# A change to a kernel

A Trainium2 kernel in Tile for eight cores. Each change is traced through the code before it is run; then its result is given, and at the end why.

## The inputs

From the reference program:

~~~python
D_MODEL = 1024
BATCH = 1
SEQ = 2048
DEPTH = 1
CTX_LEN = 256
GRID_W = 64
D_INNER = 2 * D_MODEL
W_POOL = D_INNER // 2
W_SSD = D_INNER - W_POOL
POOL_WINDOWS = (2, 4, 8, 16)
N_POOL_GROUPS = len(POOL_WINDOWS)
POOL_GROUP_W = W_POOL // N_POOL_GROUPS
SSD_HEADDIM = 64
SSD_HEADS = W_SSD // SSD_HEADDIM
SSD_GROUPS = 4
SSD_HEADS_PER_GROUP = SSD_HEADS // SSD_GROUPS
D_STATE = 128
D_CONV = 4
CONV_LEFT = D_CONV // 2
CHUNK = 128
N_DIR = 2
GN = SSD_GROUPS * D_STATE
CONV_DIM = W_SSD + 2 * GN
OFF_POOL_Z = W_POOL
OFF_SSD_Z = 2 * W_POOL
OFF_XBC = 2 * W_POOL + W_SSD
OFF_DT = OFF_XBC + CONV_DIM
PROJ_DIM = OFF_DT + N_DIR * SSD_HEADS
EPS = 1e-6
kernel_name = "hybrid_pool_ssd_prefix_dit_block"
_first_inputs = setup_float32
_narrow_inputs = setup_float32
~~~

The reference program's inputs, by name, type and shape, before any split over the cores:

~~~text
x: bfloat16 [1, 2048, 1024]
c: bfloat16 [1, 1024]
ctx: bfloat16 [1, 256, 1024]
c_ctx: bfloat16 [1024]
norm_w: bfloat16 [1, 1024]
w_ada: bfloat16 [1, 1024, 3072]
b_ada: bfloat16 [1, 3072]
w_in: bfloat16 [1, 1024, 5152]
conv_w: bfloat16 [1, 4, 2048]
conv_b: bfloat16 [1, 2048]
a_log: bfloat16 [1, 2, 16]
dt_bias: bfloat16 [1, 2, 16]
d_skip: bfloat16 [1, 16]
ssd_norm_w: bfloat16 [1, 1024]
pool_w: bfloat16 [1, 4, 256, 256]
pool_scale: bfloat16 [1, 1024]
w_out: bfloat16 [1, 2048, 1024]
final_norm_w: bfloat16 [1024]
~~~

## The kernel

This version passes the check below. Parts that the changes do not touch are left out, as marked.

~~~python
import ml_dtypes
import numpy as np
from concourse import bass, mybir
from concourse.libnrt import PhysicalAddress, get_dma_mask_from_physical, logical_to_physical_core_id
BF = mybir.dt.bfloat16
F32 = mybir.dt.float32
AF = mybir.ActivationFunctionType
OP = mybir.AluOpType
G8 = [list(range(8))]
ALL = ("core_a", "core_b", "hbm")
GRP = ("core_a", "core_b")
EPS = 1e-6
def input_shard_spec():
    return {
        "ctx": (None, ALL, None),
        "w_ada": (None, None, ALL),
        "b_ada": (None, ALL),
        "a_log": (None, None, GRP),
        "dt_bias": (None, None, GRP),
        "d_skip": (None, GRP),
        "pool_w": (None, GRP, None, "hbm"),
        "pool_scale": (None, ALL),
    }
# ... lines 24 to 30 left out
    def box(n, w):
        m = np.zeros((n, n))
        for t in range(n):
            lo, hi = max(t - w // 2, 0), min(t + w - w // 2, n)
            m[lo:hi, t] = 1.0 / (hi - lo)
        return m
# ... lines 37 to 47 left out
def kernel(tc, ins, outs):
    nc = tc.nc
    out = outs[0]
    V, S, P, T = nc.vector, nc.scalar, nc.gpsimd, nc.tensor
# ... lines 52 to 63 left out
    with contextlib.ExitStack() as es:
        big = es.enter_context(tc.tile_pool(name="big", bufs=1))
        sb = es.enter_context(tc.tile_pool(name="sb", bufs=1))
        dr = es.enter_context(tc.tile_pool(name="dr", bufs=1, space=bass.MemoryType.DRAM))
        ps = es.enter_context(tc.tile_pool(name="ps", bufs=1, space=bass.MemoryType.PSUM))
        def mm_ps(name="mm"):
            return ps.tile([128, 512], F32, name=name, tag="mm", bufs=4)
        def tr_ps(name="tr", dt=BF, n=1024):
            return ps.tile([128, n], dt, name=name, tag="tr", bufs=2)
        def sm_ps(name="sm"):
            return ps.tile([128, 512], F32, name=name, tag="sm", bufs=2)
        xc = big.tile([32, 1024], BF, name="xc", offset=130144)
        nc.sync.dma_start(out=xc[:], in_=ins["ctx"][0])
        cb = sb.tile([128, 384], BF, name="cb")
        nc.sync.dma_start(out=cb[:], in_=cb_d[:])
        warm = sb.tile([1, 8], F32, name="warm")
        V.memset(warm[:], 0.0)
        S.activation(warm[:], warm[:], AF.Silu)
        rows1 = big.tile([24, 128], BF, name="rows1", offset=147552)
        rowsb = big.tile([3, 128], BF, name="rowsb", offset=142432)
# ... lines 84 to 87 left out
        xi = [big.tile([128, 1024], BF, name=f"xi{q}", offset=52800 + 2048 * q) for q in range(2)]
        for q in range(2):
            nc.sync.dma_start(out=xi[q][:], in_=x_in[0, bass.ds(pid * 128 + q * 1024, 128), :])
        wada = big.tile([128, 8, 384], BF, name="wada", offset=124000)
# ... lines 92 to 94 left out
        cf = big.tile([128, 384], F32, name="cf", offset=144480)
        wu = big.tile([128, 8, 256], BF, name="wu", offset=115808)
        wx = big.tile([128, 8, 256], BF, name="wx", offset=66560)
        wb = big.tile([128, 8, 128], BF, name="wb", offset=70656)
        wdz = big.tile([128, 8, 264], BF, name="wdz", offset=72704)
        wc = big.tile([128, 8, 128], BF, name="wc", offset=76928)
        wz = big.tile([128, 8, 128], BF, name="wz", offset=78976)
        S.dma_start(out=wx[:], in_=w_k[:, :, bass.ds(g * 256 + 3072, 256)])
        S.dma_start(out=wb[:], in_=w_k[:, :, bass.ds(g * 128 + 4096, 128)])
        dtb_in = sb.tile([1, 8], BF, name="dtb_in")
        nc.sync.dma_start(out=dtb_in[:], in_=ins["dt_bias"][:].rearrange("a d h -> a (d h)"))
        al_in = sb.tile([128, 8], BF, name="al_in")
        nc.sync.dma_start(out=al_in[:], in_=ins["a_log"][:].rearrange("a d h -> (a d h)").partition_broadcast(128))
        dsk_in = sb.tile([128, 4], BF, name="dsk_in")
        nc.sync.dma_start(out=dsk_in[:], in_=ins["d_skip"][0].partition_broadcast(128))
        hmask = sb.tile([128, 2], F32, name="hmask")
        nc.sync.dma_start(out=hmask[:], in_=half_d[bass.ds(half * 128, 128), :])
        nc.sync.dma_start(out=cf[:], in_=cf_d[:])
        wdt32 = big.tile([128, 8, 32], BF, name="wdt32", offset=147040)
        rows2 = big.tile([21, 128], BF, name="rows2", offset=147808)
# ... lines 115 to 119 left out
        P.dma_start(out=rows2[8:12, :], in_=cw[:, bass.ds(g * 128 + 1024, 128)])
        P.dma_start(out=rows2[12:16, :], in_=cw[:, bass.ds(g * 128 + 1536, 128)])
# ... lines 122 to 130 left out
        P.dma_start(out=rows2[20:21, :], in_=ins["pool_scale"][:])
        nwr = sb.tile([128, 256], BF, name="nwr")
# ... lines 133 to 135 left out
        cbr = sb.tile([128, 256], BF, name="cbr")
        V.memset(cbr[:], 0.0)
        P.dma_start(out=cbr[0:1, :], in_=cbias[bass.ds(g * 256, 256)].rearrange("(j p) -> j p", j=1))
        wlin = sb.tile([128, 2, 128], BF, name="wlin")
        ptab = sb.tile([128, 384], BF, name="ptab")
        ones_f = big.tile([128, 128], F32, name="ones_f", offset=146016)
        P.memset(ones_f[:], 1.0)
        ones_b = sb.tile([128, 128], BF, name="ones_b")
        P.memset(ones_b[:], 1.0)
        with tc.manual_schedule(engines={mybir.EngineType.DVE}):
            t1 = tr_ps("t1")
            T.transpose(t1[:, 0:24], rows1[:], ident[0:24, 0:24])
            ss = sb.tile([128, 3], F32, name="ss")
            rs = sb.tile([128, 3], F32, name="rs")
            V.memset(ss[:], 1.0)
            junk = [big.tile([128, 1024], BF, name=f"junk{q}", offset=o) for q, o in ((0, 63040), (1, 140384))]
# ... lines 152 to 155 left out
            cols1 = sb.tile([128, 24], F32, name="cols1")
            V.tensor_copy(cols1[:], t1[:, 0:24])
            silc = sb.tile([128, 2, 8], BF, name="silc")
# ... lines 159 to 169 left out
            hms = big.tile([128, 9, 8, 132], BF, name="hms", offset=148576)
            hcT = big.tile([128, 8, 32], BF, name="hcT", offset=65088)
            xn = [big.tile([128, 1024], BF, name=f"xn{q}", offset=56896 + 2048 * q) for q in range(3)]
            def rsqrt(dst, x, n=2):
                np_, w = x.shape[0], x.shape[1]
                uid[0] += 1
                hx = sb.tile([128, w], F32, name=f"rq_h{uid[0]}", tag=f"rq_h{w}", bufs=2)
                y = sb.tile([128, w], F32, name=f"rq_y{uid[0]}", tag=f"rq_y{w}", bufs=2)
                t = sb.tile([128, w], F32, name=f"rq_t{uid[0]}", tag=f"rq_t{w}", bufs=2)
# ... lines 179 to 200 left out
            colsb = sb.tile([128, 3], F32, name="colsb")
            V.tensor_copy(colsb[:], t3[:, 0:3])
            modo = sb.tile([128, 3, 2], F32, name="modo")
# ... lines 204 to 241 left out
        modv = sb.tile([128, 24, 2], F32, name="modv")
        hmA = big.tile([128, 8, 8, 132], BF, name="hmA", offset=0)
        hmB = big.tile([128, 8, 8, 132], BF, name="hmB", offset=16896)
        hmc = big.tile([128, 8, 8, 32], BF, name="hmc", offset=132192)
# ... lines 246 to 276 left out
        wo = big.tile([128, 16, 1024], BF, name="wo", offset=33792)
        wo_d = ins["w_out"][0].rearrange("(k p) c -> p k c", p=128)
        def other_half():
            P.tensor_copy(hms[:, 8, 0, 131:132], wz[:, 7, 0:1])
            with tc.collective(replica_groups=G8, shared_outs=[hmB[:]], sems=1, stream="in2") as cc:
# ... lines 282 to 287 left out
                cc.wait_inc(cc.sems[0], i3, acquire=[hmB[:]])
            P.tensor_copy(wo[:, 0:16:2, 0:1], hms[:, 8:9, 0, 131:132].broadcast_to([128, 8, 1]))
            for j in range(8):
                nc.sync.dma_start(out=wo[:, j * 2 : j * 2 + 2, :], in_=wo_d[:, j * 2 : j * 2 + 2, :])
        with tc.manual_schedule(engines={mybir.EngineType.DVE, mybir.EngineType.PE, mybir.EngineType.Activation, mybir.EngineType.Pool}):
            sh_b = sb.tile([128, 8, 2], BF, name="sh_b")
            V.tensor_copy(sh_b[:], modv[:, 0:8, :])
            A = sb.tile([128, 2, 8], F32, name="A")
# ... lines 296 to 301 left out
            wctx = big.tile([128, 8, 384], BF, name="wctx", offset=81024)
            wdtc = big.tile([128, 8, 8], BF, name="wdtc", offset=148064)
            wlat = big.tile([128, 8, 904], BF, name="wlat", offset=101344)
# ... lines 305 to 313 left out
            bcol = sb.tile([128, 5, 2], F32, name="bcol")
            def bias_col(js):
                bp = sm_ps("bp")
                for n, j in enumerate(js):
                    for k in range(8):
                        T.matmul(
                            bp[:, 2 * n : 2 * n + 2],
                            wsrc[j][:, k, woff[j] : woff[j] + 128],
                            sh_b[:, k, :],
                            start=(k == 0),
                            stop=(k == 7),
                        )
                V.tensor_copy(bcol[:, js[0] : js[-1] + 1, :], bp[:, 0 : 2 * len(js)])
            bias_col([0, 1, 2])
            grow = sb.tile([128, 1024], BF, name="grow")
            dgs = []
            for k in range(8):
                dg = big.tile([128, 128], BF, name=f"dg{k}", offset=140384 + 256 * k)
                P.tensor_scalar(dg[:], ident, modv[:, 16 + k, 0:1], None, OP.mult)
                dgs.append(dg)
            hmn = big.tile([128, 8, 256], BF, name="hmn", offset=136288)
# ... lines 335 to 345 left out
            brow_zs = big.tile([128, 264], BF, name="brow_zs", offset=142944)
            V.memset(brow_zs[:], 0.0)
            V.tensor_copy(brow_zs[0:1, 8:264], brow_ps[0:1, 16:272])
            dtrow = sb.tile([1, 2, 8], F32, name="dtrow")
# ... lines 350 to 356 left out
            uT = [big.tile([128, 1027], BF, name=f"uT{t}", offset=87296 + 2080 * t) for t in range(4)]
            uTc = [big.tile([128, 259], BF, name=f"uTc{t}", offset=95616 + 544 * t) for t in range(3)]
# ... lines 359 to 374 left out
            for kk in range(2):
                gp = mm_ps("gp")
                for k in range(4):
                    T.matmul(gp[:, k * 128 : k * 128 + 128], ones_b[:], dgs[kk * 4 + k][:], start=True, stop=True)
                S.copy(grow[:, kk * 512 : kk * 512 + 512], gp[:])
            dtb_ps = sm_ps("dtb_ps")
            T.matmul(dtb_ps[:, 0:16], ones_f[0:1, :], dtrow[:].rearrange("p c m -> p (c m)"), start=True, stop=True)
            dtb = sb.tile([128, 2, 8], F32, name="dtb")
            V.tensor_copy(dtb[:], dtb_ps[:, 0:16])
            hal = sb.tile([128, 8, 4], BF, name="hal")
# ... lines 385 to 393 left out
            cols2 = sb.tile([128, 21], F32, name="cols2")
            V.tensor_copy(cols2[:], t2[:, 0:21])
            diag = big.tile([128, 16, 128], BF, name="diag", offset=97248)
# ... lines 397 to 403 left out
            diagd = sb.tile([128, 4, 128], BF, name="diagd")
            dsk = sb.tile([128, 4], F32, name="dsk")
            V.tensor_copy(dsk[:], dsk_in[:])
            mneg = sb.tile([128, 256], BF, name="mneg")
            V.tensor_scalar(mneg[:], cb[:, 128:384], 1e30, -1e30, OP.mult, OP.add)
            a8 = sb.tile([128, 8], F32, name="a8")
            dtv = sb.tile([128, 10, 8], F32, name="dtv")
            zs = sb.tile([128, 8, 256], BF, name="zs")
# ... lines 412 to 434 left out
            def project(q, t):
                pl = mm_ps("pl")
                for k in range(8):
                    T.matmul(
                        pl[:],
                        wlat[:, k, ccols[t] : ccols[t] + 128],
                        hmA[:, 4 * q : 4 * q + 4, k, 0:128],
                        start=(k == 0),
                        stop=(k == 7),
                    )
                return q, t, pl
            def evac(qtp):
                q, t, pl = qtp
                dst = uT[t][:, 2 + 512 * q : 514 + 512 * q]
                if t == 3 or t == 2:
                    S.activation(dst, pl[:], AF.Identity, bias=bcol[:, t, 0:1])
                else:
                    V.tensor_scalar(dst, pl[:], bcol[:, t, 0:1], None, OP.add)
            pls = [project(0, 2), project(0, 3), project(0, 0)]
            dta = sb.tile([128, 10, 8], F32, name="dta")
            e_ = sb.tile([128, 10, 8], F32, name="e_")
            lg = sb.tile([128, 10, 8], F32, name="lg")
            po = sb.tile([128, 10, 8], F32, name="po")
            mk = sb.tile([128, 10, 8], mybir.dt.uint32, name="mk")
            dt = sb.tile([128, 10, 8], F32, name="dt")
            adt = sb.tile([128, 10, 8], F32, name="adt")
# ... lines 461 to 473 left out
            lnd = sb.tile([128, 8, 8], F32, name="lnd")
            acl = sb.tile([128, 8, 8], F32, name="acl")
# ... lines 476 to 482 left out
            ac = sb.tile([128, 20, 8], F32, name="ac")
# ... lines 484 to 489 left out
            acT_ps = ps.tile([128, 512], F32, name="acT_ps", tag="sm", bufs=2)
            T.transpose(acT_ps[0:64, 0:128], ac[:, 2:10, :].rearrange("p c m -> p (c m)"), cf[:, 0:128])
            acT = sb.tile([64, 128], F32, name="acT")
            V.tensor_copy(acT[:], acT_ps[0:64, 0:128])
            eaT = big.tile([64, 128], BF, name="eaT", offset=148192)
            S.activation(eaT[:], acT[:], AF.Exp)
            ea_d = dr.tile([64, 128], BF, name="ea_d")
            nc.sync.dma_start(out=ea_d[:], in_=eaT[:])
            ac_d = dr.tile([64, 128], F32, name="ac_d")
# ... lines 499 to 501 left out
            dcy = sb.tile([128, 10, 8], F32, name="dcy")
            S.activation(dcy[:], tot, AF.Exp)
            tmp = sb.tile([128, 10, 8], F32, name="tmp")
            wst = sb.tile([128, 10, 8], F32, name="wst")
# ... lines 506 to 509 left out
            tots = sb.tile([128, 8, 8], F32, name="tots")
            V.tensor_copy(tots[:, :, 0:4], tot[:, 9:1:-1, 0:4])
            V.tensor_copy(tots[:, :, 4:8], tot[:, 2:10, 4:8])
            aft = sb.tile([128, 9, 8], F32, name="aft")
# ... lines 514 to 517 left out
            wend = sb.tile([128, 8, 8], F32, name="wend")
# ... lines 519 to 540 left out
            SC = [big.tile([128, 2, 8, 128], BF, name=f"SC{i}", offset=sc_o[i]) for i in range(8)]
            ar_o = [132192, 136288, 140384, 144480, 148576, 87296, 91392, 132192]
            segs = {}
            def decay(i, after=None):
                AR = big.tile([128, 8, 128], F32, name=f"AR{i}", offset=ar_o[i])
# ... lines 546 to 556 left out
            def decay_mask(i):
                AR = segs[i]
                av = AR[:].rearrange("p (d h) l -> p d h l", d=2)
                V.tensor_tensor(
                    av,
                    av,
                    mneg[:].rearrange("p (d l) -> p d l", d=2).unsqueeze(2).broadcast_to([128, 2, 4, 128]),
                    OP.add,
                )
            def decay_bias(i):
                AR = segs[i]
                P.tensor_tensor(AR[:], AR[:], acl[:, i, :].unsqueeze(2).broadcast_to([128, 8, 128]), OP.add)
                biased.add(i)
            biased = set()
            def decay_exp(i):
                if i in biased:
                    S.activation(SC[i][:, 0], segs[i][:], AF.Exp)
                    return
                for m in range(8):
                    S.activation(SC[i][:, 0, m, :], segs[i][:, m, :], AF.Exp, bias=acl[:, i, m : m + 1])
            for i in (3, 4, 0, 1, 2):
                decay(i)
            zp = sb.tile([128, 2048], BF, name="zp")
            def nat(a, n):
                return half * (2 * n) + n * a if a < 2 else (1 - half) * (2 * n) + n * (a - 2)
            def zp_block(a):
                src = hmA if a < 2 else hmB
                pz = mm_ps("pzp")
                for k in range(8):
                    T.matmul(
                        pz[:],
                        wlat[:, k, 776:904],
                        src[:, 4 * (a % 2) : 4 * (a % 2) + 4, k, 0:128],
                        start=(k == 0),
                        stop=(k == 7),
                    )
                S.activation(zp[:, bass.ds(nat(a, 512), 512)], pz[:], AF.Identity, bias=bcol[:, 4, 0:1])
            for j in range(7, 12):
                P.tensor_tensor(wo[:, j, :], wo[:, j, :], grow[:], OP.mult)
            def wo_gate(j):
                V.tensor_tensor(wo[:, j, :], wo[:, j, :], grow[:], OP.mult)
            BT = sb.tile([128, 10, 128], BF, name="BT")
            CT = sb.tile([128, 8, 128], BF, name="CT")
            xt = sb.tile([128, 10, 256], BF, name="xt")
            Bt = sb.tile([128, 10, 128], BF, name="Bt")
            def conv_ch(t, src, o, n, dst):
                pv = mm_ps("pv")
                for k in range(4):
                    T.matmul(pv[:, 0:n], diag[:, t * 4 + k, :], src[:, o + k : o + k + n], start=(k == 0), stop=(k == 3))
                S.activation(dst, pv[:, 0:n], AF.Silu, bias=cbcol[t])
            def conv_tok(src, o, i):
                pv = mm_ps("pvt")
                for t in range(2):
                    for k in range(4):
                        T.matmul(
                            pv[:, t * 128 : t * 128 + 128],
                            src[t][:, o + k : o + k + 128],
                            diag[:, t * 4 + k, :],
                            start=(k == 0),
                            stop=False,
                        )
                    T.matmul(
                        pv[:, t * 128 : t * 128 + 128],
                        ones_b[:],
                        cbr[:, t * 128 : t * 128 + 128],
                        start=False,
                        stop=True,
                    )
                S.activation(xt[:, i, :], pv[:, 0:256], AF.Silu)
            hctx = sb.tile([128, 512], F32, name="hctx")
            def weigh(eng, dst, i, w):
                eng.tensor_tensor(
                    dst.rearrange("p (d h c) -> p d h c", d=2, h=4),
                    xt[:, i, :].rearrange("p (h c) -> p h c", h=4).unsqueeze(1).broadcast_to([128, 2, 4, 64]),
                    w.rearrange("p (d h) -> p d h", d=2).unsqueeze(3).broadcast_to([128, 2, 4, 64]),
                    OP.mult,
                )
            xw = [
                big.tile([128, 512], BF, name=f"xw{i}", offset=(160864 + 1024 * i if i < 2 else 152672 + 1024 * (i - 2)))
                for i in range(10)
            ]
            def bcast8(ap):
                return ap.unsqueeze(2).broadcast_to([128, 8, 64])
            def v8(ap):
                return ap.rearrange("p (m c) -> p m c", m=8)
            def bt_rows(i0, n):
                tb = tr_ps("tb")
                for i in range(n):
                    T.transpose(tb[:, i * 128 : i * 128 + 128], BT[:, i0 + i, :], ident)
                S.copy(Bt[:, i0 : i0 + n, :], tb[:, 0 : n * 128])
            def ctx_state(s_):
                pst = sm_ps("pst")
                T.matmul(pst[:, 0:256], Bt[:, s_, :], xw[s_][:, 0:256], start=True, stop=True)
                T.matmul(pst[:, 256:512], Bt[:, 1 - s_, :], xw[1 - s_][:, 256:512], start=True, stop=True)
                if s_ == 0:
                    V.tensor_copy(hctx[:], pst[:])
                else:
                    V.tensor_tensor(v8(hctx[:]), v8(hctx[:]), bcast8(dcx[:]), OP.mult)
                    V.tensor_tensor(hctx[:], hctx[:], pst[:], OP.add)
            dcx = sb.tile([128, 8], F32, name="dcx")
            V.tensor_copy(dcx[:, 0:4], dcy[:, 1, 0:4])
            V.tensor_copy(dcx[:, 4:8], dcy[:, 0, 4:8])
            wsel = sb.tile([128, 8, 4], F32, name="wsel")
            asel = sb.tile([128, 4], F32, name="asel")
            V.tensor_copy(wsel[:], wend[:, :, bass.ds(half * 4, 4)])
            V.tensor_copy(asel[:], aft[:, 8, bass.ds(half * 4, 4)])
            xes = []
            def end_weigh(i):
                xe = big.tile([128, 256], BF, name=f"xe{i}", offset=162912 + 512 * (i % 4))
                V.tensor_tensor(
                    xe[:].rearrange("p (h c) -> p h c", h=4),
                    xt[:, 2 + i, :].rearrange("p (h c) -> p h c", h=4),
                    wsel[:, i, :].unsqueeze(2).broadcast_to([128, 4, 64]),
                    OP.mult,
                )
                xes.append(xe)
            def end_state(i):
                T.matmul(zend[:, 0:256], Bt[:, 2 + i, :], xes[i][:], start=(i == 0), stop=(i == 7))
            conv_ch(2, uTc[2], 0, 256, BT[:, 0:2, :])
            for i in range(2):
                conv_tok(uTc, i * 128, i)
                weigh(V, xw[i][:], i, wst[:, i, :])
            conv_ch(2, uT[2], 0, 512, BT[:, 2:6, :])
            bt_rows(0, 2)
            conv_ch(2, uT[2], 512, 512, BT[:, 6:10, :])
            ctx_state(0)
            conv_ch(3, uT[3], 0, 512, CT[:, 0:4, :])
            ctx_state(1)
            for i in (3, 4, 0):
                decay_mask(i)
                decay_bias(i)
            conv_ch(3, uT[3], 512, 512, CT[:, 4:8, :])
            conv_tok(uT, 0, 2)
            def carry(i):
                P.tensor_tensor(SC[i][:, 1], SC[i][:, 1], CT[:, i : i + 1, :].broadcast_to([128, 8, 128]), OP.mult)
            for i in range(4):
                carry(i)
            zend = mm_ps("zend")
            bt_rows(2, 4)
            for i in range(8):
                if i > 0:
                    conv_tok(uT, i * 128, 2 + i)
                if i == 2:
                    bt_rows(6, 4)
                end_weigh(i)
                if i in (1, 2):
                    decay_mask(i)
                if i >= 2:
                    end_state(i - 2)
            end_state(6)
            end_state(7)
            htmp = sb.tile([128, 256], F32, name="htmp")
            esel = sb.tile([128, 256], BF, name="esel")
            V.tensor_tensor(
                htmp[:, 0:256].rearrange("p (h c) -> p h c", h=4),
                hctx[:, bass.ds(half * 256, 256)].rearrange("p (h c) -> p h c", h=4),
                asel[:].unsqueeze(2).broadcast_to([128, 4, 64]),
                OP.mult,
            )
            V.tensor_tensor(esel[:], htmp[:, 0:256], zend[:, 0:256], OP.add)
            ercv = big.tile([128, 8, 256], BF, name="ercv", offset=97248)
            with tc.collective(replica_groups=G8, shared_outs=[ercv[:]], sems=1, stream="st") as cc:
                inc = cc.remote_dma_broadcast_einops(
                    ercv[:], esel[:], remote_sem=cc.sems[0], repeat="R p f -> S p R f"
                )
                cc.wait_inc(cc.sems[0], inc, acquire=[ercv[:]])
            Gms = []
            def gram(b):
                gps = mm_ps("gps")
                for j in range(4):
                    i = b * 4 + j
                    T.matmul(gps[:, j * 128 : j * 128 + 128], BT[:, 2 + i, :], CT[:, i, :], start=True, stop=True)
                Gm = big.tile([128, 4, 128], BF, name=f"Gm{b}", offset=162912 + 1024 * b)
                S.copy(Gm[:], gps[:])
                for j in range(4):
                    Gms.append(Gm[:, j, :])
            for i in (5, 6):
                decay(i, esel)
            gram(0)
            gram(1)
            wuT = big.tile([128, 2, 1024], BF, name="wuT", offset=119904)
            for cc_ in range(2):
                tw = tr_ps(f"tw{cc_}")
                for k in range(8):
                    T.transpose(
                        tw[:, k * 128 : k * 128 + 128], wu[:, k, cc_ * 128 : cc_ * 128 + 128], ident
                    )
                S.copy(wuT[:, cc_, :], tw[:])
            def masked(i, eng=V):
                eng.tensor_tensor(
                    SC[i][:, 0], SC[i][:, 0], Gms[i].unsqueeze(1).broadcast_to([128, 8, 128]), OP.mult
                )
            wul = big.tile([128, 8, 128], BF, name="wul", offset=160864)
            for kk in range(2):
                wp = mm_ps("wp")
                for k in range(4):
                    for cc_ in range(2):
                        T.matmul(
                            wp[:, k * 128 : k * 128 + 128],
                            wuT[:, cc_, (kk * 4 + k) * 128 : (kk * 4 + k) * 128 + 128],
                            wlin[:, cc_, :],
                            start=(cc_ == 0),
                            stop=(cc_ == 1),
                        )
                V.tensor_tensor(
                    wul[:, kk * 4 : kk * 4 + 4, :],
                    wp[:].rearrange("p (k c) -> p k c", k=4),
                    A[:, 0, kk * 4 : kk * 4 + 4].unsqueeze(2).broadcast_to([128, 4, 128]),
                    OP.mult,
                )
            vA = big.tile([128, 16, 128], BF, name="vA", offset=115808)
            def pool_in(b):
                src, r0 = (hmA if b < 2 else hmB), (b % 2) * 4
                pv = mm_ps("pva")
                for j in range(4):
                    for k in range(8):
                        T.matmul(
                            pv[:, j * 128 : j * 128 + 128],
                            src[:, r0 + j, k, 0:128],
                            wul[:, k, :],
                            start=(k == 0),
                            stop=(k == 7),
                        )
                S.copy(vA[:, b * 4 : b * 4 + 4, :], pv[:])
            for i in (2, 9, 3, 8):
                weigh(V, xw[i][:], i, wst[:, i, :])
            for i in (4, 7, 5, 6):
                weigh(P, xw[i][:], i, wst[:, i, :])
            carry(4)
            carry(5)
            decay_exp(3)
            decay_exp(4)
            pool_in(0)
            decay_exp(0)
            dcp = sb.tile([128, 8, 8], F32, name="dcp")
            V.tensor_copy(dcp[:, :, 0:4], dcy[:, 2:10, 0:4])
            V.tensor_copy(dcp[:, :, 4:8], dcy[:, 9:1:-1, 4:8])
            hb = big.tile([128, 8, 512], BF, name="hb", offset=144480)
            hcur = sb.tile([128, 512], F32, name="hcur0", tag="hcur", bufs=1)
            V.tensor_copy(hcur[:], hctx[:])
            oth = g * 2 + 1 - half
            V.tensor_copy(
                hcur[:].rearrange("p (d c) -> p d c", d=2)[:, bass.ds(1 - half, 1), :],
                ercv[:, bass.ds(oth, 1), :],
            )
            psts = []
            def rec_mm(s_):
                pst = sm_ps("pst")
                T.matmul(pst[:, 0:256], Bt[:, 2 + s_, :], xw[2 + s_][:, 0:256], start=True, stop=True)
                T.matmul(pst[:, 256:512], Bt[:, 9 - s_, :], xw[9 - s_][:, 256:512], start=True, stop=True)
                psts.append(pst)
            def rec_step(s_, hcur):
                V.tensor_copy(hb[:, s_, 0:256], hcur[:, 0:256])
                V.tensor_copy(hb[:, 7 - s_, 256:512], hcur[:, 256:512])
                if s_ == 7:
                    return hcur
                pst = psts[s_]
                if s_ % 3 == 2:
                    hnew = sb.tile([128, 512], F32, name=f"hcur{s_ + 1}", tag="hcur", bufs=1)
                else:
                    hnew = big.tile([128, 512], F32, name=f"hcur{s_ + 1}", offset=119904 + 2048 * (s_ % 3))
                V.tensor_tensor(v8(hnew[:]), v8(hcur[:]), bcast8(dcp[:, s_, :]), OP.mult)
                V.tensor_tensor(hnew[:], hnew[:], pst[:], OP.add)
                return hnew
            def pool_rows(b):
                for half_, dst in ((0, rb), (1, nv)):
                    pr = mm_ps("pr")
                    for j in range(4):
                        T.matmul(
                            pr[:, j * 128 : j * 128 + 128],
                            vA[:, b * 4 + j, :],
                            ptab[:, half_ * 128 : half_ * 128 + 128],
                            start=True,
                            stop=True,
                        )
                    o = dst[:, :, bass.ds(nat(b, 8), 8)].rearrange("p c r -> p r c")
                    i_ = pr[:].rearrange("p (r c) -> p r c", r=8)
                    if half_ == 0:
                        V.tensor_copy(o, i_)
                    else:
                        S.copy(o, i_)
            def pool_cols(b8):
                tb = tr_ps("tbp")
                for b in range(8):
                    c0 = (b8 * 8 + b) * 4
                    T.transpose(
                        tb[:, b * 128 : b * 128 + 128],
                        rb[:, c0 : c0 + 4, :].rearrange("p c r -> p (c r)"),
                        ident,
                    )
                V.tensor_copy(tB[:, b8 * 8 : b8 * 8 + 8, :], tb[:])
            def pool_out(a):
                pf = mm_ps("pf")
                for b in range(4):
                    c0 = a * 16 + b * 4
                    T.matmul(
                        pf[:, b * 128 : b * 128 + 128],
                        ident,
                        nv[:, c0 : c0 + 4, :].rearrange("p c r -> p (c r)"),
                        start=True,
                        stop=False,
                    )
                    T.matmul(
                        pf[:, b * 128 : b * 128 + 128], tB[:, a * 4 + b, :], ptab[:, 256:384], start=False, stop=True
                    )
                for h in range(2):
                    V.scalar_tensor_tensor(
                        psnd[:].rearrange("p q s (h t) -> p h t q s", h=2)[:, h, a * 16 : a * 16 + 16],
                        pf[:].rearrange("p (c r) -> p c r", c=16)[:, :, h * 16 : h * 16 + 16].rearrange(
                            "p c (q s) -> p c q s", q=2
                        ),
                        cols2[:, 20:21],
                        zp[:].rearrange("p (h q s c) -> p h c q s", h=2, q=2, c=64)[:, h, a * 16 : a * 16 + 16],
                        OP.mult,
                        OP.mult,
                    )
            def pool_exchange():
                with tc.collective(replica_groups=G8, shared_outs=[prcv[:]], sems=1, stream="po") as cc:
                    inc = cc.remote_dma_broadcast_einops(
                        prcv[:], psnd[:], remote_sem=cc.sems[0], rearrange="R p q S t -> S p q R t"
                    )
                    cc.wait_inc(cc.sems[0], inc, acquire=[prcv[:]])
            gss, gts, pys = [None, None], [None] * 8, {}
            def ssd_chunk(i):
                q, j = i // 4, i % 4
                if j == 0:
                    gss[q] = sb.tile([128, 2, 4], F32, name="gs", tag="gs", bufs=2)
                py = sm_ps("py")
                for h in range(4):
                    o_ = py[:, h * 64 : h * 64 + 64]
                    xh = xt[:, 2 + i, h * 64 : h * 64 + 64]
                    T.matmul(o_, diagd[:, h, :], xh, start=True, stop=False)
                    for d in range(2):
                        m = d * 4 + h
                        T.matmul(o_, SC[i][:, 0, m, :], xh, start=False, stop=False)
                        T.matmul(o_, SC[i][:, 1, m, :], hb[:, i, m * 64 : m * 64 + 64], start=False, stop=(d == 1))
                pys[i] = py
            def ssd_gate(i):
                q, j = i // 4, i % 4
                py = pys[i]
                gt = big.tile([128, 256], BF, name=f"gt{i}", offset=(31232 if q == 0 else 136288) + 512 * j)
                V.tensor_tensor(gt[:], py[:, 0:256], zs[:, i, :], OP.mult)
                jg = big.tile([128, 256], BF, name=f"jg{i}", offset=33280)
                S.activation(jg[:], gt[:], AF.Square, scale=1.0 / 16.0, accum_out=gss[q][:, 0, j : j + 1])
                gts[i] = gt
            def ssd_norm(q):
                gs = gss[q]
                V.tensor_scalar(gs[:, 0, :], gs[:, 0, :], EPS, None, OP.add)
                rsqrt(gs[:, 1, :], gs[:, 0, :])
                for j in range(4):
                    gt = gts[q * 4 + j]
                    V.scalar_tensor_tensor(gt[:], gt[:], gs[:, 1, j : j + 1], nwr[:], OP.mult, OP.mult)
            def ssd_send(q):
                snd = big.tile([128, 2, 8, 64], BF, name=f"snd{q}", offset=12288 + 2048 * q)
                rcv = big.tile([128, 2, 8, 64], BF, name=f"rcv{q}", offset=160864 + 2048 * q)
                for j in range(4):
                    gt = gts[q * 4 + j]
                    tg = tr_ps("tg")
                    for t in range(2):
                        T.transpose(tg[:, t * 128 : t * 128 + 128], gt[:, t * 128 : t * 128 + 128], ident)
                    S.copy(
                        snd[:, :, 2 * j : 2 * j + 2, :].rearrange("p c s t -> p c (s t)"),
                        tg[:, 0:256].rearrange("p (c l) -> p c l", c=2),
                    )
                with tc.collective(replica_groups=G8, shared_outs=[rcv[:]], sems=1, stream=f"ss{q}") as cc:
                    inc = cc.remote_dma_broadcast_einops(
                        rcv[:], snd[:], remote_sem=cc.sems[0], rearrange="R p c S t -> S p c R t"
                    )
                    cc.wait_inc(cc.sems[0], inc, acquire=[rcv[:]])
                return rcv
            accs = {}
            def out_pool(q, n):
                po_ = mm_ps("po")
                T.matmul(po_[:], ident, xo[q][:, n * 512 : n * 512 + 512], start=True, stop=False)
                for r in range(8):
                    T.matmul(po_[:], prcv[:, q, r, :], wo[:, r, n * 512 : n * 512 + 512], start=False, stop=False)
                accs[q, n] = po_
            def out_ssd(q, n, rcv, fs, jk):
                po_ = accs[q, n]
                pn = rcv[:].rearrange("p c r t -> p c (r t)")
                for gg in range(4):
                    for c in range(2):
                        T.matmul(
                            po_[:],
                            pn[:, c, gg * 128 : gg * 128 + 128],
                            wo[:, 8 + gg * 2 + c, n * 512 : n * 512 + 512],
                            start=False,
                            stop=(gg == 3 and c == 1),
                        )
                S.activation(
                    jk[:, n * 512 : n * 512 + 512], po_[:], AF.Square, scale=1.0 / 32.0, accum_out=fs[:, n : n + 1]
                )
            def finish(q, rcv):
                jk = big.tile([128, 1024], BF, name=f"jk{q}", offset=140384)
                ots = [
                    big.tile([128, 512], BF, name=f"ot{q}{n}", offset=(142432, 138336)[q] + 1024 * n) for n in range(2)
                ]
                fs = sb.tile([128, 2], F32, name=f"fs{q}")
                fr = sb.tile([128, 2], F32, name=f"fr{q}")
                for n in range(2):
                    out_ssd(q, n, rcv, fs, jk)
                V.scalar_tensor_tensor(fr[:, 0:1], fs[:, 0:1], EPS, fs[:, 1:2], OP.add, OP.add)
                rsqrt(fr[:, 1:2], fr[:, 0:1])
                for n in range(2):
                    V.scalar_tensor_tensor(
                        ots[n][:], accs[q, n][:], fr[:, 1:2], fw[:, n * 512 : n * 512 + 512], OP.mult, OP.mult
                    )
                return ots
            def collect(q, ots):
                ogs = [
                    big.tile([128, 8, 512], BF, name=f"og{q}{n}", offset=(66560, 144480)[q] + 8192 * n) for n in range(2)
                ]
                with tc.collective(
                    replica_groups=G8, shared_outs=[ogs[0][:], ogs[1][:]], sems=2, stream=f"out{q}"
                ) as cc:
                    for arm in tc.SwitchCoreId([mybir.EngineType.Pool]):
                        base = arm.logical - arm.logical % 8
                        r = arm.logical % 8
                        ph = logical_to_physical_core_id(base, arm.node_id_4, trn_type="TRN2")
                        pa = PhysicalAddress.from_phys(ph, node_id=arm.node_id_4)
                        for n in range(2):
                            cc.remote_dma(
                                ogs[n][:, r, :],
                                ots[n][:],
                                remote_sem=cc.sems[n],
                                pid=pa.pnc,
                                routing_id=pa.rid,
                                dma_engine_mask=get_dma_mask_from_physical(arm.pa.phys, ph),
                            )
                        if r == 0:
                            m = sum(
                                bin(
                                    get_dma_mask_from_physical(
                                        logical_to_physical_core_id(base + k, arm.node_id_4, trn_type="TRN2"), ph
                                    )
                                ).count("1")
                                for k in range(8)
                            )
                            for n in range(2):
                                cc.wait_inc(cc.sems[n], m, acquire=[ogs[n][:]])
                o_v = out[0].rearrange("(h q r t) d -> h q t r d", h=2, q=2, r=8)
                with tc.If(pid == 0):
                    for n in range(2):
                        for h in range(2):
                            nc.sync.dma_start(
                                out=o_v[h, q, :, :, n * 512 : n * 512 + 512], in_=ogs[n][h * 64 : h * 64 + 64, :, :]
                            )
            decay(7)
            rec_mm(0)
            rec_mm(1)
            zp_block(0)
            hcur = rec_step(0, hcur)
            wo_gate(0)
            decay_exp(1)
            rec_mm(2)
            zp_block(1)
            hcur = rec_step(1, hcur)
            wo_gate(1)
            carry(6)
            decay_exp(2)
            rec_mm(3)
            pool_in(1)
            decay_mask(5)
            hcur = rec_step(2, hcur)
            wo_gate(2)
            carry(7)
            decay_mask(6)
            rec_mm(4)
            pool_in(2)
            hcur = rec_step(3, hcur)
            wo_gate(3)
            masked(3, P)
            decay_exp(5)
            rec_mm(5)
            zp_block(2)
            decay_mask(7)
            hcur = rec_step(4, hcur)
            masked(4, P)
            rec_mm(6)
            decay_exp(6)
            pool_in(3)
            decay_exp(7)
            hcur = rec_step(5, hcur)
            masked(1)
            zp_block(3)
            hcur = rec_step(6, hcur)
            hcur = rec_step(7, hcur)
            masked(0)
            masked(2)
            for j in range(4, 7):
                P.tensor_tensor(wo[:, j, :], wo[:, j, :], grow[:], OP.mult)
            rb = big.tile([128, 64, 32], BF, name="rb", offset=0)
            nv = big.tile([128, 64, 32], BF, name="nv", offset=4096)
            tB = big.tile([128, 16, 128], BF, name="tB", offset=8192)
            psnd = big.tile([128, 2, 8, 128], BF, name="psnd", offset=16896)
            prcv = big.tile([128, 2, 8, 128], BF, name="prcv", offset=20992)
            xo = [big.tile([128, 1024], BF, name=f"xo{q}", offset=25088 + 2048 * q) for q in range(2)]
            for q in range(2):
                for h in range(2):
                    nc.sync.dma_start(
                        out=xo[q][h * 64 : h * 64 + 64, :],
                        in_=x_in[0, bass.ds(pid * 64 + (h * 1024 + q * 512), 64), :],
                    )
            fw = big.tile([128, 1024], BF, name="fw", offset=29184)
            nc.sync.dma_start(out=fw[:], in_=ins["final_norm_w"][:].partition_broadcast(128))
            for b in range(4):
                pool_rows(b)
            S.activation(zp[:], zp[:], AF.Silu)
            ssd_chunk(0)
            ssd_gate(0)
            ssd_chunk(1)
            ssd_gate(1)
            masked(5, P)
            masked(6, P)
            masked(7, P)
            pool_cols(0)
            pool_cols(1)
            ssd_chunk(2)
            ssd_gate(2)
            pool_out(0)
            pool_out(1)
            ssd_chunk(3)
            ssd_gate(3)
            pool_out(2)
            pool_out(3)
            pool_exchange()
            for j in range(12, 16):
                P.tensor_tensor(wo[:, j, :], wo[:, j, :], grow[:], OP.mult)
            ssd_norm(0)
            ssd_chunk(4)
            ssd_chunk(5)
            out_pool(0, 0)
            r0 = ssd_send(0)
            ssd_gate(4)
            ssd_gate(5)
            ssd_chunk(6)
            ssd_gate(6)
            ssd_chunk(7)
            ssd_gate(7)
            out_pool(0, 1)
            ssd_norm(1)
            o0 = finish(0, r0)
            r1 = ssd_send(1)
            out_pool(1, 0)
            collect(0, o0)
            out_pool(1, 1)
            o1 = finish(1, r1)
            collect(1, o1)
~~~

## The check

Each version is built for the chip and then run in the instruction-level simulator with its race detector on. The run must end, and the outputs must be finite and agree with the reference within bounds. A version can fail by a data race, a semaphore race, a deadlock, NaN or inf, wrong values, a read of memory that it has not written, or a refusal by the build. The simulator fills memory that was never written with NaN and refuses most reads of bytes that still belong to an earlier tile. Tile gives a tile its slot at its first write; tiles of one tag take their slots in the order in which the code first writes them, while other ready work may be reordered; a deadlock over slots is found when the kernel is built.

## Change 1, to the kernel above

~~~diff
--- before.py
+++ after.py
@@ -806,9 +806,11 @@
                 T.matmul(pst[:, 256:512], Bt[:, 9 - s_, :], xw[9 - s_][:, 256:512], start=True, stop=True)
                 psts.append(pst)
             def rec_step(s_, hcur):
-                V.tensor_copy(hb[:, s_, 0:256], hcur[:, 0:256])
-                V.tensor_copy(hb[:, 7 - s_, 256:512], hcur[:, 256:512])
+                def keep():
+                    V.tensor_copy(hb[:, s_, 0:256], hcur[:, 0:256])
+                    V.tensor_copy(hb[:, 7 - s_, 256:512], hcur[:, 256:512])
                 if s_ == 7:
+                    keep()
                     return hcur
                 pst = psts[s_]
                 if s_ % 3 == 2:
@@ -817,6 +819,7 @@
                     hnew = big.tile([128, 512], F32, name=f"hcur{s_ + 1}", offset=119904 + 2048 * (s_ % 3))
                 V.tensor_tensor(v8(hnew[:]), v8(hcur[:]), bcast8(dcp[:, s_, :]), OP.mult)
                 V.tensor_tensor(hnew[:], hnew[:], pst[:], OP.add)
+                keep()
                 return hnew
             def pool_rows(b):
                 for half_, dst in ((0, rb), (1, nv)):
@@ -1018,19 +1021,17 @@
             pool_in(1)
             decay_mask(5)
             hcur = rec_step(2, hcur)
-            wo_gate(2)
             carry(7)
             decay_mask(6)
             rec_mm(4)
             pool_in(2)
             hcur = rec_step(3, hcur)
-            wo_gate(3)
             masked(3, P)
             decay_exp(5)
             rec_mm(5)
             zp_block(2)
+            hcur = rec_step(4, hcur)
             decay_mask(7)
-            hcur = rec_step(4, hcur)
             masked(4, P)
             rec_mm(6)
             decay_exp(6)
@@ -1069,6 +1070,8 @@
             masked(5, P)
             masked(6, P)
             masked(7, P)
+            for j in range(2, 4):
+                P.tensor_tensor(wo[:, j, :], wo[:, j, :], grow[:], OP.mult)
             pool_cols(0)
             pool_cols(1)
             ssd_chunk(2)
~~~

### Trace

1. The hunks in order.
 - Hunk 1: in `rec_step`, the two `V.tensor_copy` writes of `hb` move into a local `keep()`, called at once when `s_ == 7`.
 - Hunk 2: for `s_` 0 to 6, `keep()` now runs after both writes of `hnew`. Buffers: `hb`, tag `hcur` (bufs=1), the `big` offsets 119904 and 121952, and PSUM `pst`.
 - Hunk 3: `wo_gate(2)` and `wo_gate(3)` leave DVE, and `rec_step(4, hcur)` precedes `decay_mask(7)`.
 - Hunk 4: Pool multiplies `wo[:, 2]` and `wo[:, 3]` by `grow` after `masked(7, P)`.

2. Late binding: which tile does `keep()` copy? It closes over the parameter `hcur` and over `s_`. `rec_step` assigns only `hnew`, never `hcur`, and each `keep()` runs inside its own call. It copies the incoming state, as before. At `s_ = 7` there is no `hnew`, and `keep()` runs before the return.

3. Can `hnew` land on the bytes of `hcur`, now that `hcur` is read after `hnew` is written? Size: 512 × 4 = 2048 bytes. By trip:
 - s_=0: hcur0 (tag slot) to hcur1 at 119904.
 - s_=1: hcur1 to hcur2 at 121952.
 - s_=2: hcur2 to hcur3 (tag slot).
 - s_=3: hcur3 to hcur4 at 119904.
 - s_=4: hcur4 to hcur5 at 121952.
 - s_=5: hcur5 to hcur6 (tag slot).
 - s_=6: hcur6 to hcur7 at 119904.

 Source and destination never coincide.

4. Does a slot's previous holder still have a read to come? The single `hcur` slot passes from hcur0 to hcur3 at s_=2; hcur0's last read is `keep()` of s_=0, two steps earlier on DVE. hcur3 passes to hcur6 at s_=5, with its last read in `keep()` of s_=3. At 119904, hcur1 yields to hcur4 at s_=3 after its read in s_=1, and hcur4 to hcur7 at s_=6 after s_=4. At 121952, hcur2 yields to hcur5 at s_=4 after s_=2. No first write waits for a later instruction, so there is no slot cycle. The first holder there, `wuT` (119904 to 124000), is last read by the `wp` matmuls, far earlier; `vA` ends exactly at 115808 + 4096 = 119904.

5. `hb` takes 8 × 512 × 2 = 8192 bytes, 144480 to 152672, over AR3 and AR4. Its first write is still in `rec_step(0)`, two DVE instructions later. The last readers `decay_exp(3)` and `decay_exp(4)` stand before it in the code. `ssd_chunk(0)` is the first reader of `hb`, after `rec_step(7, hcur)`. By then columns 0:256 have been written at indices 0 to 7 and columns 256:512 at 7 to 0, so every byte is filled.

6. PSUM tag `sm` has two buffers. `rec_mm(6)` takes the slot of `psts[4]`, released by the add in `rec_step(4)`; that step comes earlier in the code, and needs only `rec_mm(4)`, already issued on PE. `rec_mm(5)` likewise needs `rec_step(3)`. `psts[6]` is read in `rec_step(6)`, after `rec_mm(6)`. The later `keep()` does not touch `pst`, so release comes sooner, if anything.

7. Does `decay_mask(7)`, now after `rec_step(4)`, come too late? It adds `mneg` into AR7; its consumer `decay_exp(7)` follows `pool_in(3)`. `decay(7)` precedes both, though its body is partly left out. `rec_step(4)` needs nothing from AR7. In between, Pool has `masked(4, P)`, which uses SC4 and not AR7.

8. Gating of `wo`, counted once per index: DVE 0 and 1; Pool 7 to 11, 4 to 6, the new 2 and 3, and 12 to 15. All sixteen appear once. Could `out_pool` see an ungated row 2 or 3? `out_pool(0, 0)` reads `wo[:, r, ...]` for r = 0 to 7 and comes after the new loop, so Tile records a read after the Pool write and supplies the semaphore.

9. Legality and neighbours on Pool: `wo` and `grow` are SBUF bf16 tiles, so the Trainium skill's bar on GpSimd touching PSUM is not met. `grow` remains live for rows 12 to 15. The Pool neighbours `masked(7, P)` and the later exchange share no bytes with `wo` rows 2 and 3, which lie inside 33792 to 66560. The DMA filling `wo` is in `other_half`, printed in part: rows 2 and 3 come from its j = 1 transfer, with no dependence on this Pool work.

10. Weighing: the riskiest new access is the copy of `hcur` after `hnew` is written. The `s_ % 3` rotation closes it, since three places serve two live states and each reuse follows the old holder's `keep()`. The moved gates keep their count and stay ahead of `out_pool(0, 0)`. No fault is found; the forecast is a pass.

Verdict before the run: it passes the check (chance of passing: 94 in 100).

### Result

The version passed the check.

## Why change 1 passed

A near version produced NaN or inf:

~~~text
concourse.bass_interp.WorkerFailure: Worker process crashed during simulation: 1 (exit code 1), 2 (exit code 1), 3 (exit code 1), 4 (exit code 1), 5 (exit code 1), 6 (exit code 1), 7 (exit code 1), 8 (exit code 1)
Worker 1 raised bass_rust.NonfiniteError: dt.float32@AR7_1279_set+256:[[1024, 128], [1, 128]]_acted has 6265 nonfinite elements, 38.238525390625%
(The other workers' errors are in this exception's `raised`, and on stderr.)
~~~

From that version to this one:

~~~diff
--- before.py
+++ after.py
@@ -1032,4 +1032,5 @@
             zp_block(2)
             hcur = rec_step(4, hcur)
+            decay_mask(7)
             masked(4, P)
             rec_mm(6)
@@ -1038,5 +1039,4 @@
             decay_exp(7)
             hcur = rec_step(5, hcur)
-            decay_mask(7)
             masked(1)
             zp_block(3)
~~~

The place that breaks most easily is the pair `decay_mask(7)` and `decay_exp(7)`, since this change moves the mask. `decay_mask` adds `mneg`, built by `V.tensor_scalar(mneg[:], cb[:, 128:384], 1e30, -1e30, OP.mult, OP.add)`, so masked entries reach about -1e30 and their exponential is 0. Index 7 is never given to `decay_bias`, so `decay_exp(7)` runs eight activations, each over 128 columns of `segs[7]`. Tile orders the write and read of AR7 by their order in the code.

Here `decay_mask(7)` stands right after `hcur = rec_step(4, hcur)`, ahead of `decay_exp(7)`. The near version put it after `rec_step(5, hcur)`, below `decay_exp(7)`. The exponential then read unmasked sums, and the message names that read: AR7, offset 256 (m = 2), 128 columns, 6265 of 16384 elements nonfinite. Overflow of large positive exponents is the likely mechanism. The rule comes from the code and the message: mask before exponential.

The late `keep()` holds because `hnew` never takes the place of `hcur`: with `s_ % 3`, states alternate among 119904, 121952 and the `hcur` slot. The moved `wo` rows 2 and 3 are gated once, before `out_pool(0, 0)`.

The trace in hindsight. The forecast was right. Step 7 decided the risk that the near version exposes: `decay_mask(7)` precedes "its consumer `decay_exp(7)`". Steps 3 and 4 closed the late `keep()`; recounted, the three places and the 4096 bytes of `wuT` hold.

Step 6 is false in "needs only `rec_mm(4)`": `rec_step(4)` also reads the state from `rec_step(3)` and `dcp`, both earlier in the code, so its conclusion stands. Step 2's "assigns only `hnew`" leaves out `pst = psts[s_]`; `hcur` is still never rebound, so that conclusion stands too.

Step 9's "share no bytes" rests for `masked(7, P)` on `sc_o`, which is left out. Step 7 likewise left the body of `decay` unseen. The pass settles both for this checker; neither was run on a chip.

To carry over. When a masking step is moved within a hand-ordered sequence, find the exponential that consumes the same tile and check that the mask still precedes it in the code.
